# A change to a kernel

A Trainium2 kernel in Tile. Each change is traced through the code before it is run; then its result is given, and at the end why.

## The inputs

From the reference program:

~~~python
D_MODEL = 1024
BATCH = 1
SEQ = 256
DEPTH = 2
GRID_W = 64
CTX_LEN = 256
EPS = 1e-6
N_MOD = 6
SSD_HEADS = 16
SSD_HEAD_DIM = 64
SSD_INNER = SSD_HEADS * SSD_HEAD_DIM
SSD_GROUPS = 4
SSD_STATE = 128
SSD_CONV = 5
SSD_CHUNK = 128
SSD_BC = SSD_GROUPS * SSD_STATE
SSD_CONV_DIM = SSD_INNER + 2 * SSD_BC
SSD_STATE_COLS = SSD_CONV_DIM + 2 * SSD_HEADS
CF_CH = 1024
CF_KERNEL = 31
AB_IN = SSD_INNER + SSD_STATE_COLS + 2 * CF_CH
AB_OUT = SSD_INNER + CF_CH
HG_HEADS = 8
HG_DK = 128
HG_DV = D_MODEL // HG_HEADS
HG_KEY = HG_HEADS * HG_DK
HG_VAL = HG_HEADS * HG_DV
HG_CHUNK = 64
HG_IN = HG_KEY + 2 * HG_VAL + 2 * HG_KEY
N_EXPERTS = 16
N_EXPERT_GROUPS = 4
EXPERTS_PER_GROUP = N_EXPERTS // N_EXPERT_GROUPS
TOP_K = 2
D_EXPERT = 512
N_EVEN = (DEPTH + 1) // 2
N_ODD = DEPTH // 2
kernel_name = "hybrid_ssd_conformer_hgrn2_moe_dit"
~~~

The reference program's inputs, by name, type and shape:

~~~text
x: float32 [1, 256, 1024]
c: float32 [1, 1024]
ctx: float32 [1, 256, 1024]
c_ctx: float32 [1024]
mod_w: float32 [2, 1024, 6144]
mod_b: float32 [2, 6144]
norm_mix_g: float32 [2, 1024]
norm_ffn_g: float32 [2, 1024]
router_w: float32 [1024, 16]
router_b: float32 [16]
moe_w_gate: float32 [2, 16, 1024, 512]
moe_w_up: float32 [2, 16, 1024, 512]
moe_w_down: float32 [2, 16, 512, 1024]
ab_w_in: float32 [1, 1024, 5152]
ssd_conv_w: float32 [1, 5, 2048]
ssd_conv_b: float32 [1, 2048]
ssd_dt_bias: float32 [1, 2, 16]
ssd_a_log: float32 [1, 2, 16]
ssd_d: float32 [1, 16]
ssd_norm_g: float32 [1, 1024]
cf_dw_w: float32 [1, 31, 1024]
cf_dw_b: float32 [1, 1024]
cf_ln_g: float32 [1, 1024]
cf_ln_b: float32 [1, 1024]
ab_w_out: float32 [1, 2048, 1024]
hg_w_in: float32 [1, 1024, 5120]
hg_lb: float32 [2, 1024]
hg_norm_g: float32 [1, 128]
hg_w_out: float32 [1, 1024, 1024]
final_norm_g: float32 [1024]
~~~

## The kernel

This version passes the check below. Parts that the changes do not touch are left out, as marked.

~~~python
from contextlib import ExitStack
import concourse.bass as bass
import concourse.tile as tile
from concourse import mybir
F32 = mybir.dt.float32
BF16 = mybir.dt.bfloat16
F32R = mybir.dt.float32r
I32 = mybir.dt.int32
AF = mybir.ActivationFunctionType
ALU = mybir.AluOpType
AX = mybir.AxisListType
PSUM = bass.MemoryType.PSUM
# ... lines 13 to 17 left out
NEXP = 16
def bc(ap, shape):
    return ap.to_broadcast(shape)
class Stream:
# ... lines 22 to 25 left out
        self.tiles = {}
        self.loaded = 0
        self.rings = []
        self.held = False
# ... lines 30 to 34 left out
    def ring(self, tiles, last=None):
        self.rings.append((list(tiles), len(self.plan) if last is None else self.index[last] + 1))
        self.fill()
    def hold(self, held, fence=None):
        self.held, self.fence = held, fence
# ... lines 40 to 44 left out
    def fill(self):
        while self.loaded < min(len(self.plan), self.limit) and not self.held:
# ... lines 47 to 64 left out
    def done(self, key):
        _, r, t = self.tiles.pop(key)
        r.append(t)
        self.fill()
def build(tc, I, out, dbg=None, stop=None, marks=None):
# ... lines 70 to 97 left out
    live, pend = [], []
# ... lines 99 to 102 left out
    def step(us=0.0, rate=0.0):
# ... lines 104 to 111 left out
        while credit[0] >= 1.0 and bgq:
            bgq.pop(0)[1]()
            credit[0] -= 1.0
    def drain():
        n = 0
        while live or pend:
# ... lines 118 to 125 left out
    class Slots:
# ... lines 127 to 140 left out
        def take(self, *a):
            n = 0
            while (x := self.now(*a)) is None:
# ... lines 144 to 147 left out
        def main(self, *a):
            n = 0
            while (x := self.now(*a)) is None:
# ... lines 151 to 170 left out
    def plan_moe(l):
# ... lines 172 to 177 left out
        for e in range(NEXP):
# ... lines 179 to 183 left out
        down(NEXP - 1)
# ... lines 185 to 196 left out
    for i in range(3, 8):
        for q in range(2):
            FILL.append(("cvg", i, q))
            for _ in range(2 if i < 7 else 0):
# ... lines 201 to 215 left out
    moe_last = [("d", l, NEXP - 1, 1) for l in range(2)]
# ... lines 217 to 254 left out
    def load_rows(name, ap, eng):
# ... lines 256 to 258 left out
        while o < n:
# ... lines 260 to 355 left out
    def row_bcast(dst, col):
        for _ in row_bcast_steps(dst, col):
# ... lines 358 to 371 left out
    class Pieces:
# ... lines 373 to 376 left out
        def ahead(self):
            while self.n < len(self.lst):
# ... lines 379 to 486 left out
    def cf_evac(i, av, ag):
        while (us := US.now()) is None:
# ... lines 489 to 491 left out
        while (sgs := SGS.now()) is None:
# ... lines 493 to 533 left out
    def mod_task(l, b, slots=ACC):
# ... lines 535 to 562 left out
    def conv5(i, acc):
# ... lines 564 to 575 left out
        for _ in range(3):
# ... lines 577 to 619 left out
    def moe_pieces(l):
# ... lines 621 to 624 left out
        for e in range(NEXP):
            keys += [(n, l, e, kh) for n in "gu" for kh in range(2)] + (down(e - 1) if e else [])
        for key in keys + down(NEXP - 1):
# ... lines 628 to 712 left out
    def stile(name, shape, bufs=1, dt=F32):
# ... lines 714 to 774 left out
    def group(t, g):
# ... lines 776 to 801 left out
        while t not in CB:
# ... lines 803 to 815 left out
        while (t, g // 2) not in YB:
# ... lines 817 to 827 left out
    def rest(t, hf):
        xv = heads(xs[t][hf])
        while not {(t, 2 * hf), (t, 2 * hf + 1), *((n, hf) for n in readers[t])} <= Xused:
            yield
        GP.tensor_tensor(xv, xv, bc(dskip[:, 8 * hf:8 * hf + 8, None], [128, 8, 64]), op=ALU.mult)
        for d in range(2):
# ... lines 834 to 836 left out
            while (name, hf) not in ready:
# ... lines 838 to 850 left out
        while not {(t, 2 * hf), (t, 2 * hf + 1)} <= Ydone:
# ... lines 852 to 862 left out
    def tiles_of(pace):
        n = 0
        for t in range(4):
            begin(cb(t))
            for g in range(4):
# ... lines 868 to 871 left out
                for _ in range(pace):
                    yield
                while nlive[0] > 3:
# ... lines 875 to 917 left out
    def z_norm():
        while len(zdone) < 8:
# ... lines 920 to 931 left out
    while bgq:
# ... lines 933 to 973 left out
    def router_pair(X, streams, xg, pr, hf):
# ... lines 975 to 978 left out
        while ("p", pr) not in RT:
# ... lines 980 to 1016 left out
        if hf:
# ... lines 1018 to 1026 left out
            if not last:
                while "rows" not in RT:
# ... lines 1029 to 1059 left out
    def layer_norm():
        while None in co:
# ... lines 1062 to 1115 left out
    def until(f):
        n = 0
        while not f():
# ... lines 1119 to 1270 left out
    def moe(l, X, streams, mem, beside, then):
# ... lines 1272 to 1279 left out
        def mt(name, shape, bufs=1, dt=F32):
# ... lines 1281 to 1321 left out
        live = []
# ... lines 1323 to 1370 left out
        def stage_d(e, ag, au):
# ... lines 1372 to 1375 left out
            for _ in range(5 if e < NEXP - 1 else 1):
# ... lines 1377 to 1403 left out
        def run_all():
            while live:
# ... lines 1406 to 1428 left out
        for e in range(NEXP):
            if e == NEXP - 5:
                begin(beside())
            if e == NEXP - 3:
# ... lines 1433 to 1436 left out
            for _ in gemm3(ag, lhs, 0, 8, 7):
                pass
            for j, _ in enumerate(gemm3(au, lhs, 0, 8, 7)):
                if j == 1 and e + 1 < NEXP:
                    begin(stage_b(e + 1))
                if j == 3 and e + 3 < NEXP:
                    begin(stage_a(e + 3))
            begin(stage_d(e, ag, au))
            if e:
                for _ in down(e - 1):
                    pass
        run_all()
        for _ in down(NEXP - 1):
# ... lines 1450 to 1457 left out
        with tc.If(most > CAP):
            rvD = dram.tile([128, nt * 5, 16], F32, name=f"rvD{l}")
            SY.dma_start(rvD[:, :, :], rv.bitcast(F32).rearrange("p t i e -> p (t i) e"))
            with tc.For_i(0, NEXP, 1) as e:
# ... lines 1462 to 1470 left out
                for b in range(1, NB):
                    DV.tensor_scalar(col[:, :, 0], col[:, :, 0], -float(CAP), None, op0=ALU.add)
                    *_, (ir, ig, ws) = slots(col[:, :, 0:1], colr)
# ... lines 1474 to 1555 left out
    def mods_beside():
        for b in range(8, 9):
            mod_task(1, b)
        for _ in range(4):
            step()
    S.ring([rows_g], last=("u", 0, NEXP - 5, 1))
# ... lines 1562 to 1569 left out
    def hwt(name, shape, bufs=1, dt=F32):
# ... lines 1571 to 1630 left out
    def block(t0, nt, sink):
        lhs = lhs_in(t0)
        accs = [ACC.main() for _ in range(nt)]
# ... lines 1634 to 1645 left out
    def scan(hb, d, v, kk):
# ... lines 1647 to 1697 left out
        def qk(a, qr, kr, pk):
            while hb not in qs:
# ... lines 1700 to 1749 left out
        def result(a, y, yv):
# ... lines 1751 to 1753 left out
            else:
                while (hb, 0, a) not in odone:
# ... lines 1756 to 1822 left out
    def readout(hb):
        while (hb, 1, 0) not in odone or (hb, 1, 1) not in odone:
# ... lines 1825 to 1836 left out
        for a in range(2):
            while (hb, a) not in gate:
# ... lines 1839 to 1846 left out
        while "oth" not in tail:
            yield
        for _ in range(3):
# ... lines 1850 to 1891 left out
    for hb in range(2):
# ... lines 1893 to 1899 left out
        v = [(V0, V1)[hb].main() for _ in range(4)]
# ... lines 1901 to 1903 left out
        else:
            accs = [ACC.main() for _ in range(4)]
# ... lines 1906 to 1919 left out
        for d in range(2):
# ... lines 1921 to 1933 left out
            fs = [FS.main() for _ in range(4)]
# ... lines 1935 to 1947 left out
    for hf in range(2):
        g = [FS.main() for _ in range(2)]
# ... lines 1950 to 1954 left out
        if hf == 0:
            m2 = LB.main().ap.rearrange("p j c -> p (j c)")
            def rows1():
                yield from row_bcast_steps(m2, lambda c: modc[1][:, 16 + c, 0:1])
                while not {(1, b) for b in range(6, 10)} <= mods_done:
# ... lines 1960 to 2021 left out
    mp = st.enter_context(tc.tile_pool(name="mp1", bufs=1, side="right"))
    def mt(name, shape, bufs=1, dt=F32):
# ... lines 2024 to 2041 left out
    fg = [wp.tile([128, 512], F32, name="fg", tag="tmp", bufs=2) for _ in range(2)]
# ... lines 2043 to 2053 left out
    def run1():
        while live1:
# ... lines 2056 to 2075 left out
            pv = p[:, 0:4 * n * CAP].rearrange("p (k i l) -> p k i l", k=4, i=n)
            for k in range(4):
                for t in range(2):
                    mm(pv[:, k], h[t][:, 4 * kh + k], oh[:, t, 0:n, 0].bitcast(F32), k == 0 and t == 0, t == 1)
                if k % 2:
                    yield
            SC.activation(x[:, 4 * kh:4 * kh + 4], pv, AF.Copy)
            yield
            yield
        yield x
    def hidden_half(acc, x, w, kh, o):
        for k in range(4):
            for c in range(2):
                mm(acc[CAP * c:CAP * c + CAP, o:o + 256], x[:, 4 * kh + k], w[:, k, 256 * c:256 * c + 256],
                   kh == 0 and k == 0, kh == 1 and k == 3)
            if k % 2:
                yield
    def hidden(acc):
        s_ = mt("sg", [128, 256])
        SC.activation(s_, acc[:, 0:256], AF.Silu)
        DV.tensor_tensor(s_, s_, acc[:, 256:512], op=ALU.mult)
        yield
        yield
        p = ps_tr()
        for j in range(2):
            PE.transpose(p[:, 128 * j:128 * j + 128], s_[:, 128 * j:128 * j + 128], ident)
        yield
        a = mt("hT", [128, 2, 2, CAP], 2)
        SC.activation(a.rearrange("p j c l -> p (j c l)"), p[:, 0:256], AF.Copy)
        yield a
    def down1(a, w, tw):
        y = ps_tr()
        for k in range(4):
            for hf in range(2):
                mm(y[CAP * hf:CAP * hf + CAP], a[:, k % 2, k // 2], w[k // 2][:, k % 2, 512 * hf:512 * hf + 512],
                   k == 0, k == 3)
            if k % 2:
                yield
        yield
        o, z = mt("yo", [128, 512]), [mt(f"z{i}", [128, 512], dt=F32R) for i in range(2)]
        DV.scalar_tensor_tensor(o, y, tw[:, 1:2], gh, op0=ALU.mult, op1=ALU.mult)
        a, b = slice(0, CAP), slice(CAP, 2 * CAP)
        SC.activation(z[0][a], o[a], AF.Copy)
        DV.tensor_tensor(z[0][b], o[a], z[0][a].bitcast(F32), op=ALU.subtract)
        SC.activation(z[1][b], o[b], AF.Copy)
        GP.tensor_tensor(z[1][a], o[b], z[1][b].bitcast(F32), op=ALU.subtract)
        yield z
    def add1(z, tw, last):
        back = mt("back", [128, T], dt=F32R)
        DV.tensor_scalar(back, itok, tw[:, 0:1], None, op0=ALU.is_equal)
        for t in range(2):
            for hf in range(2):
                mm(res[t][hf], back[:, 128 * t:128 * t + 128], z[hf], False, last)
    OH, TW, XT1, HT1 = {}, {}, {}, {}
    def value(g, put):
        for v in g:
            if v is None:
                yield
            else:
                put(v)
    def stage_a(q):
        OH[q] = pair_tile()
        for i in range(2):
            e = 2 * q + i
            yield from value(slots1(OH[q][:, :, i], rv[:, :, 0:1, e].bitcast(F32), rv[:, :, :, e]),
                             lambda v: TW.update({e: v}))
    def stage_b(q):
        yield from value(gather1(OH.pop(q), 2), lambda v: XT1.update({2 * q + i: v[:, :, i] for i in range(2)}))
    def stage_d(e, acc):
        yield
        yield from value(hidden(acc), lambda v: HT1.update({e: v}))
    def stage_e(e, a):
        tw = TW.pop(e)
        keys = [("d", 1, e, hf) for hf in range(2)]
        g = down1(a, [S.get(k) for k in keys], tw)
        n = 0
        for v in g:
            n += 1
            if n == 3:
                for k in keys:
                    S.done(k)
            if v is None:
                yield
        for _ in range(4 if e < NEXP - 1 else 0):
            yield
        add1(v, tw, e == NEXP - 1)
    def rows_on(dst, col):
        for hf in range(2):
            p = ps_tr()
            for c in range(4):
                PE.transpose(p[:, 128 * c:128 * c + 128], bc(col(4 * hf + c), [128, 128]), ident)
            yield
            dst(hf, p)
            yield
    begin1(stage_a(0))
    run1()
    begin1(stage_b(0))
    begin1(stage_a(1))
    run1()
    begin1(rows_on(lambda hf, p: SC.activation(gh[CAP * hf:CAP * hf + CAP], p[CAP * hf:CAP * hf + CAP], AF.Copy),
                   lambda c: modc[1][:, 40 + c, 0:1]))
    for e in range(NEXP):
        if e == 8:
            begin1(rows_on(lambda hf, p: SC.activation(fg[hf], p, AF.Copy),
                           lambda c: par("fin_g", c)))
        while e not in XT1:
            step1()
        x, acc = XT1.pop(e), ps_y()
        for i, n in enumerate("gu"):
            for kh in range(2):
                key = (n, 1, e, kh)
                for _ in hidden_half(acc, x, S.get(key), kh, 256 * i):
                    step1()
                S.done(key)
                q = e // 2
                if (i, kh, e % 2) == (1, 0, 0) and q + 1 < NEXP // 2:
                    begin1(stage_b(q + 1))
                if (i, kh, e % 2) == (1, 0, 1) and q + 2 < NEXP // 2:
# ... lines 2194 to 2200 stand in the diff
                step1()
    while NEXP - 1 not in HT1:
        step1()
    SC.activation(epsc[:, 1:2], epsc[:, 0:1], AF.Sqrt)
    begin1(stage_e(NEXP - 1, HT1.pop(NEXP - 1)))
    run1()
    mark("comb1")
    nw = [0]
    most = nc.values_load(cnti[0:1, 0:1], min_val=0, max_val=T)
    with tc.If(most > CAP):
        rvD = dram.tile([128, 8, 16], F32, name="rvD1")
        SY.dma_start(rvD[:, :, :], rv.bitcast(F32).rearrange("p t i e -> p (t i) e"))
        with tc.For_i(0, NEXP, 1) as e:
            col, colr = mt("col", [128, 2, 4]), mt("colr", [128, 2, 4], dt=F32R)
            SY.dma_start(col.rearrange("p t (i o) -> p (t i) o", o=1), rvD[:, :, bass.ds(e, 1)])
            DV.tensor_copy(colr, col)
            def weights(w, r0, n):
                nw[0] += 1
                t = hu[4 + nw[0] % 2].rearrange("p (k c) -> p k c", k=n)
                SY.dma_start(t, I[w][1][bass.ds(e, 1), r0:r0 + 128 * n, :].rearrange("o (k p) c -> p (o k) c", p=128))
                return t
            for b in range(1, T // CAP):
                DV.tensor_scalar(col[:, :, 0], col[:, :, 0], -float(CAP), None, op0=ALU.add)
                oh = pair_tile()
                *_, tw = slots1(oh[:, :, 0], col[:, :, 0:1], colr)
                *_, x = gather1(oh, 1)
                x = x[:, :, 0]
                acc = ps_y()
                for i, w in enumerate(("moe_w_gate", "moe_w_up")):
                    for kh in range(2):
                        for _ in hidden_half(acc, x, weights(w, 512 * kh, 4), kh, 256 * i):
                            pass
                *_, a = hidden(acc)
                *_, o = down1(a, [weights("moe_w_down", 256 * kh, 2) for kh in range(2)], tw)
                add1(o, tw, True)
    SC.activation(epsc[:, 1:2], epsc[:, 0:1], AF.Sqrt)
    ss, r = mt("fss", [128, 2, 2]), mt("fr", [128, 2])
    junk = mt("yo", [128, 512])
    for t in range(2):
        for hf in range(2):
            SC.activation(junk, res[t][hf], AF.Square, accum_out=ss[:, t, hf:hf + 1])
    DV.tensor_tensor(r, ss[:, :, 0], ss[:, :, 1], op=ALU.add)
    SC.activation(r, r, AF.Sqrt, scale=1.0 / D, bias=epsc[:, 0:1])
    DV.reciprocal(r, r)
    for t in range(2):
        for hf in range(2):
            o = XL[:, t, 512 * hf:512 * hf + 512]
            if hf and not t:
                SC.activation(o, res[t][hf], AF.Copy, scale=r[:, t:t + 1])
                GP.tensor_tensor(o, o, fg[hf], op=ALU.mult)
            else:
                DV.scalar_tensor_tensor(o, res[t][hf], r[:, t:t + 1], fg[hf], op0=ALU.mult, op1=ALU.mult)
    for t in range(2):
        for hf in range(2):
            sl = slice(512 * hf, 512 * hf + 512)
            (SC if hf else SY).dma_start(out[0, 128 * t:128 * t + 128, sl], XL[:, t, sl])
    st.close()
    stg.close()
    ctx.close()
_INS = ["x", "c", "ctx", "c_ctx", "mod_w", "mod_b", "norm_mix_g", "norm_ffn_g", "router_w", "router_b",
        "moe_w_gate", "moe_w_up", "moe_w_down", "ab_w_in", "ssd_conv_w", "ssd_conv_b", "ssd_dt_bias",
        "ssd_a_log", "ssd_d", "ssd_norm_g", "cf_dw_w", "cf_dw_b", "cf_ln_g", "cf_ln_b", "ab_w_out",
        "hg_w_in", "hg_lb", "hg_norm_g", "hg_w_out", "final_norm_g"]
_OUTS = [((1, 256, 1024), "float32")]
def kernel(**inputs):
    import numpy as _np
    import concourse.bacc as _bacc
    import concourse.tile as _tile
    from concourse import mybir as _mybir
    from concourse.bass_utils import run_bass_kernel_spmd as _run
    nc = _bacc.Bacc("TRN2", target_bir_lowering=False, num_devices=1)
    arrays, args = {}, {}
    for name in _INS:
        a = _np.ascontiguousarray(inputs[name])
        arrays[f"in_{name}_dram"] = a
        args[name] = nc.dram_tensor(f"in_{name}_dram", a.shape, _mybir.dt.from_np(a.dtype), kind="ExternalInput").ap()
    shape, dtype = _OUTS[0]
    out = nc.dram_tensor("out_0_dram", shape, _mybir.dt.from_np(_np.dtype(dtype)), kind="ExternalOutput").ap()
    with _tile.TileContext(nc) as tc:
        build(tc, args, out)
    r = _run(nc, [arrays], core_ids=[0])
    return r.results[0]["out_0_dram"]
~~~

## The check

Each version is built for the chip and then run in the instruction-level simulator with its race detector on. The run must end, and the outputs must be finite and agree with the reference within bounds. A version can fail by a data race, a semaphore race, a deadlock, NaN or inf, wrong values, a read of memory that it has not written, or a refusal by the build. The simulator fills memory that was never written with NaN and refuses most reads of bytes that still belong to an earlier tile. Tile gives a tile its slot at its first write; tiles of one tag take their slots in the order in which the code first writes them, while other ready work may be reordered; a deadlock over slots is found when the kernel is built. The race detector takes semaphore waits and drains, with what follows from them, as order. Queue order serves between TensorE's matmuls and transposes, except in the row-tile case below; on another engine it does not order a compute instruction's write after an earlier compute instruction's read, whatever the distance. It also counts as data races, when nothing orders them, two engines on one PSUM bank and 32-partition quadrant, reads included; two matmuls from different row tiles of one tiling mode into one bank and quadrant; and two Pool instructions in which different Q7 cores both read or both write the same 16 partitions, the cores being counted from each operand's start partition. A wait on an engine's compute instruction covers its earlier compute instructions. Most reads of SBUF or PSUM bytes last written under another tensor's name are refused, padding included.

## Change 1, to the kernel above

~~~diff
--- before.py
+++ after.py
@@ -2194,7 +2194,7 @@
                     begin1(stage_a(q + 2))
         begin1(stage_d(e, acc))
         if e:
-            while e - 1 not in HT1:
+            while e - 1 not in HT1 or (e == NEXP - 1 and e not in HT1):
                 step1()
             begin1(stage_e(e - 1, HT1.pop(e - 1)))
             for _ in range(3):
~~~

### Trace

1. The diff has one hunk, in the final loop `for e in range(NEXP)` of layer 1. The line `while e - 1 not in HT1` gains `or (e == NEXP - 1 and e not in HT1)`. It issues no instruction itself. It moves the start of `stage_e(14)` relative to `stage_d(15)`, and so touches the order of writes to tags `sg`, `hT`, `yo`, `z0`, `z1`, `back`, the `ps_tr` banks and the `res` accumulators.

2. For e = 0 to 14 the added term is false. Those trips issue exactly as before, for example e = 7 waits for `HT1[6]` only.

3. Can the new wait at e = 15 spin for ever? `begin1(stage_d(e, acc))` stands just above it, so `HT1[15]` has a live producer. That producer needs `acc`, whose 16 gate/up matmul groups are already issued, and no weights. The loop terminates.

4. Does `hT` (2 slots) suffice while `HT1[14]` is held? `hT` of 15 takes the slot of 13. `stage_e(13)` began at the end of e = 14. It had 3 `step1` calls there and 8 more in e = 15, since each of the four `hidden_half` passes yields twice. Its matmuls end by its second advance. The slot can be released, so this closes.

5. Count the advances of `stage_d(15)`: one yield of its own, two yields after the Silu, one after the transposes, then `yield a`. `HT1[15]` is set on advance 5. The bodies of `step1` and `begin1` are left out; the count takes one advance of each live generator per `step1`, in list order.

6. Count `stage_e(14)`: `down1` yields after k = 1, after k = 3, and once more, so advances 1 to 3 return None. Advance 4 writes `yo`, `z0` and `z1`, then enters `for _ in range(4 if e < NEXP - 1 else 0)`, and four yields follow. `add1(v, tw, ...)` runs on advance 8. For `stage_e(15)` that range is empty, so `z` and `add1` both come on advance 4.

7. Order before the change: `HT1[14]` is already present at e = 15, so `stage_e(14)` starts beside `stage_d(15)`. If `begin1` makes no first advance, `stage_d(15)` is at 3 after 3 steps, so `while NEXP - 1 not in HT1` gives 2 more. `stage_e(14)` is at 5 when `stage_e(15)` begins. On that count, in `run1`, `add1(14)` comes in round 3 and the `z` writes and `add1` of 15 in round 4. The order is 14, then 15.

8. Order after the change: the new wait uses up the five advances before `stage_e(14)` begins. It gets only the 3 steps, and the later `while NEXP - 1` loop is already satisfied. On the same count, it stands at 3 at `begin1(stage_e(15))`. Round 1 of `run1` writes `z0`/`z1` of 14. Round 4 brings `z0`/`z1` of 15 and `add1(15)`. Round 5 brings `add1(14)`. If `begin1` itself makes a first advance, both shift alike: 15 reaches its `z` in round 3, 14 reaches `add1` in round 4. The inversion remains.

9. Is the inversion only a matter of the sum's order? `last` is True on 15, then False on 14. By the Trainium skill's PSUM page, `last_mm` behaves as 0x0, and both use no `first_mm`, so the sum would be unharmed.

10. Do the slots allow it? `mt(name, shape, bufs=1, dt=F32)` gives `z0` and `z1` one slot each, as the calls pass only `dt=F32R`. The first write to `z0` of 15, `SC.activation(z[0][a], ...)`, needs the slot of 14. That slot is free only after `mm(res[t][hf], back..., z[hf], False, last)` of 14, its last reader.

11. Can that matmul of 14 go first? It writes the same `res[t][hf]` as the matmul of 15, which the code issues earlier, so it is ordered behind it. `back` also has one slot: 15 writes it first, and `back` of 14 waits until the matmuls of 15 have read theirs. Those need `z` of 15. The cycle closes: `z` of 15 waits on matmul 14, which waits on matmul 15, which waits on `z` of 15.

12. Other tags: `yo` of 14 is read fully on the advance that writes it, so it frees normally. `TW` and the `S.done` keys are held per expert, and 14's are given back on its advance 3. Neither adds a fault.

13. The cycle is fixed by the emission order, not by timing, and precedes any simulated run. The forecast is that the build finds a deadlock over the slots of `z0`/`z1`. The remaining doubt is the hidden stepping helper.

Verdict before the run: it deadlocks (chance of passing: 6 in 100).

### Result

The version deadlocked.

~~~text
DeadlockException: Deadlock detected!
Tile z0_10869 (needed by I-10872, InstActivation from kernel.py::2118) is waiting for a slot of tag 'z0' (without tag= or offset=, a tile's tag is its name) of pool 'mp1' (bufs=1); all of that tag's slots are held by z0_10851.
If the tiles on a line above must be live at the same time, raise bufs= for their tag or give some of them another tag.
  line 2279, in kernel: with _tile.TileContext(nc) as tc:
~~~

## Trying a fix

Steps 8, 10 and 11 found this: z0_10869 is expert 15's first z0 write in down1, and z0_10851 is expert 14's, still holding the only slot. The repair tried here emits add1 of 14 first; dropping its four idle yields does so and keeps the new wait.

~~~diff
--- before.py
+++ after.py
@@ -2157,5 +2157,5 @@
             if v is None:
                 yield
-        for _ in range(4 if e < NEXP - 1 else 0):
+        for _ in range(4 if e < NEXP - 2 else 0):
             yield
         add1(v, tw, e == NEXP - 1)
~~~

stage_e(14) writes z0 and z1 and emits add1(14) on its fourth advance, three rounds before 15 writes its own. Slots of z0, z1 and back then pass from 14 to 15 in order. No tile or byte is added, and experts 0 to 13 keep their yields. TensorE may wait for z of 14, but nothing in that chain waits for 15. The hidden stepping helper leaves a small doubt. Chance of passing: 93 in 100.

The patched version passed the check.

The run confirms that issuing `add1(14)` before the `z` writes of 15 cures the fault for the check; the patched version was not run on a chip. The longer wait stays. Given up are the four idle yields of expert 14, and with them the distance between its `z` writes and its `add1`. The round counts guess at the left-out `step1` and `begin1`. In the cause, `z0_10869` is the tile; the write is "I-10872".

## Why change 1 failed

The deciding rule is that tiles of one tag are first written in code order, and that a slot is freed only after its tile's last use, here its last reader. The order of first writes comes from the check's rules; the message confirms the held slot. The rule closes a cycle here because `add1(15)` is emitted before `add1(14)`: `back` has one slot, so `back` of 14 waits for the matmuls of 15, and these wait for `z` of 15. Before the change, the stepping of `while NEXP - 1 not in HT1` kept `add1(14)` ahead of the `z` writes of 15. That lead was all that protected these lines.

On a chip. The build stops while the instructions are being ordered, so no program exists and nothing reaches a chip.

The trace in hindsight. Steps 8, 10 and 11 decided it, and they hold. Step 3 is false in "16 gate/up matmul groups": four passes of `hidden_half` make 4 × 2 `mm` calls each, so 32 calls, in four accumulation chains (two `i` by two `c`). Its conclusion stands.

The counts of steps 4 to 6 hold: 11 `step1` calls for expert 13, five advances for `stage_d(15)`, eight and four for the two `stage_e`.

Steps 4 to 8 rested on a guess about the left-out `step1` and `begin1`. Both results fit that guess: the deadlock, and the pass of the patched version. Step 12 is false for the `TW` tile of 14: advance 3 gives back only the `S.done` keys, while `add1` still reads `tw[:, 0:1]` on advance 8. How many slots that tile's tag has is left out.

To carry over. When a change delays the start of one staged generator relative to the next, count the advances of both. Where the last reader of a tile now comes, in code order, after the first write of the tile that needs its slot, check that this reader does not wait, through any chain of data, slots or order, on that first write.
